# A change to a kernel

A Trainium2 kernel in Tile. Each change is traced through the code before it is run; then its result is given, and at the end why.

## The inputs

From the reference program:

~~~python
D_MODEL = 1024
BATCH = 1
SEQ = 1024
DEPTH = 1
DEC_BATCH = 8
DEC_SEQ = 1
PAST_LEN = 4096
PAGE_SIZE = 128
N_HEADS = 8
HEAD_DIM = 64
D_ATT = N_HEADS * HEAD_DIM
N_IDX_HEADS = 8
IDX_DIM = 64
TOPK_MAX = 256
D_RNN = D_MODEL - D_ATT
N_RNN_BLOCKS = 8
RNN_BLOCK = D_RNN // N_RNN_BLOCKS
CONV_W = 4
LRU_C = 8.0
N_BUCKETS = 32
MAX_DISTANCE = 128
D_FF = 4 * D_MODEL
DN_ALPHA = (2 * DEPTH) ** 0.25
DN_BETA = (8 * DEPTH) ** -0.25
LN_EPS = 1e-5
Q_BLOCK = 128
IN_SIZES = (D_ATT, D_ATT, D_ATT, N_IDX_HEADS * IDX_DIM, IDX_DIM, N_IDX_HEADS, D_RNN, D_RNN)
D_IN = sum(IN_SIZES)
kernel_name = "hymba_dsa_rglru_decoder_step"
_first_inputs = setup_inputs
_narrow_inputs = setup_inputs
~~~

The reference program's inputs, by name, type and shape:

~~~text
x_prompt: float32 [1, 1024, 1024]
x_sample: float32 [8, 1, 1024]
cache_k: float32 [1, 320, 128, 8, 64]
cache_v: float32 [1, 320, 128, 8, 64]
cache_k_idx: float32 [1, 320, 128, 64]
state_h: float32 [1, 8, 512]
state_conv: float32 [1, 8, 3, 512]
page_table: int32 [8, 32]
rel_bias: float32 [32, 8]
w_in: float32 [1, 1024, 3144]
conv_w: float32 [1, 4, 512]
conv_b: float32 [1, 512]
w_a: float32 [1, 8, 64, 64]
b_a: float32 [1, 8, 64]
w_x: float32 [1, 8, 64, 64]
b_x: float32 [1, 8, 64]
lru_lambda: float32 [1, 512]
w_out: float32 [1, 1024, 1024]
ln1_g: float32 [1, 1024]
ln1_b: float32 [1, 1024]
w_up: float32 [1, 1024, 4096]
b_up: float32 [1, 4096]
w_down: float32 [1, 4096, 1024]
b_down: float32 [1, 1024]
ln2_g: float32 [1, 1024]
ln2_b: float32 [1, 1024]
~~~

## The kernel

This version passes the check below. Parts that the changes do not touch are left out, as marked.

~~~python
import math
from contextlib import ExitStack
import numpy as np
import concourse.bass as bass
from concourse import mybir
F32 = mybir.dt.float32
F32R = mybir.dt.float32r
BF = mybir.dt.bfloat16
F16 = mybir.dt.float16
I32 = mybir.dt.int32
U8 = mybir.dt.uint8
U16 = mybir.dt.uint16
# ... lines 13 to 105 left out
def prep(inp):
# ... lines 107 to 136 left out
    for gi, nm in enumerate(("w_a", "w_x")):
# ... lines 138 to 151 left out
    a["ln2"] = np.stack([g["ln2_g"][0], g["ln2_b"][0]], 0)
# ... lines 153 to 177 left out
class Weave:
# ... lines 179 to 190 left out
        self.slots = {k: [0.0] * n for k, n in slots.items()}
# ... lines 192 to 195 left out
    def fire(self, name):
        self.done[name] = self.now
# ... lines 198 to 222 left out
    def run(self, *streams):
# ... lines 224 to 321 left out
def build(tc, I, O, dbg=None, stop=99):
# ... lines 323 to 335 left out
        if dbg is not None and name in dbg:
            SY.dma_start(out=dbg[name], in_=ap)
    with ctx:
        ctx.enter_context(tc.manual_schedule())
        p0 = ctx.enter_context(tc.tile_pool(name="p0", bufs=1))
        mm = ctx.enter_context(tc.tile_pool(name="mm", bufs=4, space=PSUM))
# ... lines 342 to 371 left out
        W = Weave(MARK or (lambda *a: None), mm=4, pr=2, t4=3, kf=4, V4=4, raw=2, kp=4, wh=2, wl=2, u2=2, bm=4, qbc=2, mn=4, ml=6, z=12, mv=2, sd=3, rr=4, rx=2, bst=4,
                  R00=1, R01=1, R10=1, R11=1, B11=1, B21=1, B22=1, T1=1, T2=1, T3=1, T4=1, a0=1, a1=1, a2=1, a3=1, a4=1, a5=1, ra=1, rb=1)
# ... lines 374 to 991 left out
        def g_sel():
# ... lines 993 to 1074 left out
            yield from search(0, L1)
# ... lines 1076 to 1084 left out
            yield from acount(0, L1, "mid")
# ... lines 1086 to 1098 left out
            yield from search(1, L2)
# ... lines 1100 to 1109 left out
            yield from acount(1, L2, "fin")
# ... lines 1111 to 1155 left out
        def g_bias():
# ... lines 1157 to 1170 left out
            def s2():
                SY.dma_start(out=gsc, in_=gtd.unsqueeze(0).to_broadcast([P, H, 384]))
                for h in range(H):
                    W.fire(f"gs{h}")
# ... lines 1175 to 1493 left out
        def g_fill():
            def chain(hf, i):
# ... lines 1496 to 1498 left out
                def ld():
# ... lines 1500 to 1524 left out
                return [_op("SP", 0.06, ld, [tag]), _op("ACT", _a(4 * n), sh, [tag]), _op("DVE|POOL", {"DVE": _d1(4 * n), "POOL": _pt(4 * n)}, sl),
# ... lines 1526 to 1714 left out
        W.run(("w", 4.496, g_w()), ("x", 7.293, g_x()), ("projI", 7.179, g_warm()), ("projI", 3.904, g_proji()), ("idx", 5.454, g_idx()), ("sIdx", 6.037, g_sidx()),
# ... lines 1716 to 1723 left out
        p2 = ctx.enter_context(tc.tile_pool(name="p2", bufs=1))
# ... lines 1725 to 1756 left out
        def g_out():
            def chain(i):
                c0, n = TILES[i]
                b2 = {}
                def ld(hf):
# ... lines 1762 to 1791 left out
                lz = [[_op("SP", 0.06, ld(hf), ["z"]), _op("DMA", _dma(n * 2048))] for hf in range(2)]
# ... lines 1793 to 1812 left out
        def g_ln1():
            def chain(i):
                c0, n = TILES[i]
                b2 = {}
                def a1():
                    for g in range(2):
                        z = zt[g, i][:n]
                        S.activation(out=z, in_=z, func=AF.Identity, scale=b2["sd"][:n, 0:1], bias=b2["sd"][:n, 1:2])
                def t1():
                    b2["tp"] = pr.tile([P, 2, 512], F32, name=nm("pair"), tag="pr")
                    tv = b2["tp"].rearrange("p a (m q) -> p (a m) q", q=P)
                    for m in range(8):
                        T.transpose(tv[:, m, :n], zt[m // 4, i][:n, (m % 4) * P:(m % 4 + 1) * P], ident[:n, :n])
                def x1(eng):
                    def f():
                        if eng == "DVE":
                            b2["x1"] = [mlt("x1", (P, 4, P)) for _ in range(2)]
                        tv = b2["tp"].rearrange("p a (m q) -> p (a m) q", q=P)
                        for m in range(0 if eng == "DVE" else 1, 8, 2):
                            g_, b_ = pv("ln1g")[:, m:m + 1], pv("ln1b")[:, m:m + 1]
                            if eng == "ACT":
                                S.activation(out=b2["x1"][m // 4][:, m % 4, :n], in_=tv[:, m, :n], func=AF.Identity, scale=g_, bias=b_)
                            else:
                                V.tensor_scalar(out=b2["x1"][m // 4][:, m % 4, :n], in0=tv[:, m, :n], scalar1=g_, scalar2=b_, op0=OP.mult, op1=OP.add)
                    return f
                def hi():
                    for q in range(2):
                        S.activation(out=X1H[:, q * 4:q * 4 + 4, c0:c0 + n], in_=b2["x1"][q][:, :, :n], func=AF.Copy)
                def lo():
                    for q in range(2):
                        V.tensor_tensor(out=X1L[:, q * 4:q * 4 + 4, c0:c0 + n], in0=b2["x1"][q][:, :, :n],
                                        in1=X1H[:, q * 4:q * 4 + 4, c0:c0 + n].bitcast(F32), op=OP.subtract)
                    W.fire(f"x1_{i}")
                def al():
                    for q in range(2):
                        G.tensor_scalar(out=MX[:, q * 4:q * 4 + 4, c0:c0 + n], in0=b2["x1"][q][:, :, :n], scalar1=ALPHA, scalar2=1.0,
                                        op0=OP.mult, op1=OP.mult)
                    W.fire(f"mx{i}")
                return norm_ops(b2, lambda g: zt[g, i][:n], n) + [
                    _op("ACT", 1.41, a1, [], ["sd"]), _op("PE", 0.9, t1, ["pr"], ["z", "z"]), _op("DVE", 1.22, x1("DVE"), ["ml", "ml"]),
                    _op("ACT", 1.33, x1("ACT"), [], ["pr"]), _op("ACT", _a(1024), hi), _op("DVE", _d1(1024), lo),
                    _op("POOL", _ps(1024), al, [], ["ml", "ml"])]
            for i in range(9):
                yield f"z0{i}"
                yield f"z1{i}"
                yield chain(i), 2
        NCH = 16
        late, wts, hid = {}, {}, {}
        LAST = [(768, 264), (0, 256), (256, 256), (512, 256)]
        TM = (2, 3)
        ST = range(1, NCH - 1)
        NH = NT // 2
        NG = NH // 2
        UG = [(0, 344), (344, 344), (688, 344)]
        ex, ao, bo, rt_ = {}, {}, {}, {}
        def urows(c, f):
            return wts[0][:, 2 * f], wts[0][:, 2 * f + 1]
        def arow(k):
            return wts[0][:, 4 + k, 0:1024] if k < 4 else ex["a"][:, k - 4, 0:1024]
        def g_mlw():
            def chain(c, i):
                b2 = {}
                def rows():
                    if c in ST:
                        return urows(c, i)
                    return wts[0][:, 2 * i], wts[0][:, 2 * i + 1]
                def l0():
                    if c == 0 and i == 0:
                        wts[0] = p0.tile([P, 8, NT], F32R, name=nm("wm"), tag="XL")
                        wts[NCH - 1] = wts[0]
                    b2["r"] = raw_tile(None if c == 0 else 1 - i % 2 if i < 2 else i % 2)
                    src = I["wup"][2 * c + i] if i < 2 else I["wdown"][2 * c + i - 2]
                    SY.dma_start(out=b2["r"], in_=src.rearrange("p (k m) -> p k m", k=KT))
                    b2["f"] = b2["r"].rearrange("p k m -> p (k m)")
                def l1():
                    S.activation(out=rows()[0][:, 0:1024], in_=b2["f"], func=AF.Copy)
                def l2():
                    gtt(out=rows()[1][:, 0:1024], in0=b2["f"], in1=rows()[0][:, 0:1024].bitcast(F32), op=OP.subtract)
                    W.fire(f"wt{c}{i}")
                rw = "raw" if c == 0 else ("rb", "ra", "ra", "rb")[i]
                return [_op("SP", 0.06, l0, [rw]), _op("DMA", _dma(524288)), _op("ACT", _a(1024), l1), _op("POOL", _pt4(1024), l2, [], [rw])]
            for i in range(4):
                yield chain(0, i), 1
            for i in range(4):
                yield f"wt0{i}"
            for i in range(9):
                yield f"om{i}"
            def l():
                ex["e"] = p0.tile([P, 6, NT], F32, name=nm("ex"), tag="XHa")
                ex["a"] = p0.tile([P, 2, NT], F32R, name=nm("ar"), tag="XHb")
                W.fire("ex")
            yield [_op("SP", 0.01, l)], 1
# ... lines 1905 to 1910 stand in the diff
            for x, i in sorted((((0, 1), 2), ((2, 3), 3)), key=lambda y: last[y[0]]):
                for n in list(prod)[:last[x] + 1]:
                    yield f"P{prod[n]}{NCH - 2}"
                yield chain(NCH - 1, i), 1
            for nme in ("T3", "T4"):
                yield f"P{nme}{NCH - 2}"
            for q in ("11", "12", "21", "22"):
                yield f"c{q}"
            def ld():
                late["t"] = rows8("late", F32)
                for r in range(2):
                    SY.dma_start(out=late["t"][:, r, 0:D], in_=I["ln2"][r:r + 1, :].broadcast_to([P, D]))
            yield [_op("SP", 0.12, ld), _op("DMA", _dma(1 << 20))], 1
        ar = {ST[0] - 1: {"A12": 1, "S1": 2, "S4": 3, "S3": 4, "A11": 0, "S2": 0, "A22": 5}}
        for c in ST:
            o = ar[c - 1]
            ar[c] = {"A22": o["A12"], "S1": o["S1"], "A11": o["S4"], "S4": o["S3"], "S3": o["S2"], "A12": o["A22"], "S2": o["S4"]}
        def AR(nme, c):
            return ar[c][nme]
        def g_mla():
            def chain(c):
# ... lines 1932 to 1937 stand in the diff
                def split_(nme, at, rel=()):
                    row = arow(AR(nme, c))
                    def h():
                        S.activation(out=row[:, 0:512], in_=b2[at], func=AF.Copy)
                    def l():
                        gtt(out=row[:, 512:1024], in0=b2[at], in1=row[:, 0:512].bitcast(F32), op=OP.subtract, parts=2)
                        ao[c, nme] = (row[:, 0:512], row[:, 512:1024])
                        W.fire(f"{nme}{c}")
                    return [_op("ACT", _a(512), h, [f"a{AR(nme, c)}"]), _op("POOL", _pt4(512, 2), l, [], rel)]
                def add(o, x, y, op):
                    return [_op("DVE", _d1(512), lambda: V.tensor_tensor(out=b2[o], in0=b2[x], in1=b2[y], op=op))]
                return ([_op("SP", 0.12, l0, ["ra", "rb"]), _op("DMA", _dma(1048576))] + split_("A22", "22") + add("22", "21", "22", OP.add)
                        + split_("S1", "22") + add("21", "11", "21", OP.subtract) + split_("A11", "11") + add("22", "22", "11", OP.subtract)
                        + add("11", "12", "22", OP.subtract) + split_("S4", "11") + split_("S3", "21", ["rb"])
                        + split_("A12", "12") + split_("S2", "22", ["ra"]))
# ... lines 1953 to 1959 stand in the diff
        BT = {"B11": ("ml", 4), "B21": ("z", 0), "T1": ("z", 2), "B22": ("z", 4), "T3": ("z", 6), "T2": ("z", 8), "T4": ("z", 10)}
        RB = {"B11": "R00", "T1": "R00", "T3": "R01", "B21": "R10", "T4": "R10", "B22": "R11", "T2": "R11"}
        def g_b(nme):
            prod = {"T1": ("R01", "R00"), "T3": ("R11", "R01"), "T2": ("R11", "R00"), "T4": ("R10", "R11")}.get(nme)
            wait = {"B11": ["h00"], "B21": ["h10"], "B22": ["h11"], "T1": ["h01", "bB11"], "T3": ["h11", "h01", "bT1", "bB22"],
                    "T2": ["tT3", "bB22", "bT1"], "T4": ["tT2", "bB21", "bT2"]}[nme]
            rel = {"T3": ["R01"], "T4": ["R10", "R11"], "T2": ["R00"]}.get(nme, [])
            def chain(c):
                R = rt_[c]
                def t(eng):
                    x, y = prod
                    if eng == "DVE":
                        V.tensor_tensor(out=R[RB[nme]], in0=R[x], in1=R[y], op=OP.subtract)
                    else:
                        gtt(out=R[RB[nme]], in0=R[x], in1=R[y], op=OP.subtract, parts=2)
                    W.fire(f"t{nme}{c}")
                def hi():
                    tag, k = BT[nme]
                    bo[c, nme] = (half(tag, k, "bh", F32R), half(tag, k + 1, "bl", F32R))
                    S.activation(out=bo[c, nme][0], in_=R[RB[nme]], func=AF.Copy)
                def lo(eng):
                    h, l = bo[c, nme]
                    if eng == "DVE":
                        V.tensor_tensor(out=l, in0=R[RB[nme]], in1=h.bitcast(F32), op=OP.subtract)
                    else:
                        gtt(out=l, in0=R[RB[nme]], in1=h.bitcast(F32), op=OP.subtract, parts=2)
                    W.fire(f"b{nme}{c}")
                cost = {"DVE": _d1(NH), "POOL": _pt4(NH, 2)}
                return ([_op(BD, cost, t)] if prod else []) + [_op("ACT", _a(NH), hi, [nme]), _op(BD, cost, lo, [], rel)]
            for c in ST:
                if c == 1:
                    yield "dn0"
                for w in wait:
                    yield w + str(c)
                ch = chain(c)
                yield ch, len(ch)
        BD = "DVE|DVE"
        def eacc(k):
            return ex["e"][:, 2 * k:2 * k + 2].rearrange("p r (h c) -> p (r h) c", h=2)
        def g_down():
            def tgt(w, m):
                if w[0] == "E":
                    return eacc(int(w[1]))[:, m]
                r, cc = int(w[0]) - 1, int(w[1]) - 1
                return MX[:, 4 * r + m, cc * NH:(cc + 1) * NH]
            def mms(b2, A, B, c, m):
                def f():
                    b2["pt"] = pr.tile([P, 2, 512], F32, name=nm("pair"), tag="pr")
                    wh, wl = (x[:, m * P:(m + 1) * P] for x in ao[c, A])
                    bh, bl = bo[c, B]
                    for x, (w, b) in enumerate(((wh, bh), (wh, bl), (wl, bh))):
                        for g in range(2):
                            T.matmul(b2["pt"][:, g, 0:NG], w, b[:, g * NG:(g + 1) * NG], start=(x == 0), stop=(x == 2))
                    if m == 3:
                        W.fire(f"P{B}{c}")
                return f
            def acc(b2, w, c, m, last=True):
                def f():
                    o = tgt(w, m).rearrange("p (g c) -> p g c", g=2)
                    src_ = b2["pt"][:, :, 0:NG]
                    if w[0] == "E" and c == ST[0]:
                        V.tensor_copy(out=o, in_=src_)
                    else:
                        V.tensor_tensor(out=o, in0=o, in1=src_, op=OP.add)
                    if c == ST[-1] and m == 3 and last:
                        W.fire(f"d{w}")
                return f
            pe = 6 * _pe(NG)
            dv = _d1(NH)
            def single(c, m, A, B, w):
                b2 = {}
                return [_op("PE", pe, mms(b2, A, B, c, m), ["pr"], [f"a{AR(A, c)}", B] if m == 3 else []),
                        _op("DVE", dv, acc(b2, w, c, m), [], ["pr"])]
            def double(c, m):
                b2 = {}
                return [_op("PE", pe, mms(b2, "S1", "T1", c, m), ["pr"], ["T1"] + [f"a{AR('S1', c)}"] if m == 3 else []), _op("DVE", dv, acc(b2, "22", c, m)),
                        _op("DVE", dv, acc(b2, "12", c, m, False), [], ["pr"])]
            for c in ST:
                for A, B, w in (("A11", "B11", "E0"), ("A12", "B21", "11"), ("S1", "T1", ""), ("S4", "B22", "12"), ("S3", "T3", "E2"), ("S2", "T2", "E1"), ("A22", "T4", "21")):
                    for nme in (A, "b" + B):
                        yield nme + str(c)
                    for m in range(4):
                        yield single(c, m, A, B, w) if w else double(c, m), 1, B_DS
        B_DS = 0.5
        def g_comb():
            def q(r, cc):
                return MX[:, 4 * r:4 * r + 4, cc * NH:(cc + 1) * NH]
            def add(o, x, ev):
                def f(eng):
                    if eng == "DVE":
                        V.tensor_tensor(out=o(), in0=o(), in1=x(), op=OP.add)
                    else:
                        for m in range(4):
                            gtt(out=o()[:, m], in0=o()[:, m], in1=x()[:, m], op=OP.add, parts=2)
                    W.fire(ev)
                return [_op("DVE", _d1(4 * NH), lambda: f("DVE"))]
            e = [lambda k=k: eacc(k) for k in range(3)]
            for waits, ch in ((("dE0", "d11"), add(lambda: q(0, 0), e[0], "c11")), (("dE1",), add(e[1], e[0], "u2")),
                              (("u2", "d12"), add(lambda: q(0, 1), e[1], "c12")), (("u2", "dE2"), add(e[2], e[1], "u3")),
                              (("u3", "d22"), add(lambda: q(1, 1), e[2], "c22")), (("u3", "d21"), add(lambda: q(1, 0), e[2], "c21"))):
                for w in waits:
                    yield w
                yield ch, 1
        def g_mlp():
            def up(c, gi, f):
                c0, n = (GROUPS if c == 0 else UG if c in ST else LAST)[gi]
                b2 = {}
                def m(k0=0, k1=KT):
                    if k0 == 0:
                        b2["ps"] = bank()
                    ps = b2["ps"]
                    if c in ST:
                        uh, ul = urows(c, f)
                    else:
                        uh, ul = wts[c][:, 2 * f], wts[c][:, 2 * f + 1]
                    for k in range(k0, k1):
                        wh = uh[:, k * P:(k + 1) * P]
                        wl = ul[:, k * P:(k + 1) * P]
                        T.matmul(ps[:, :n], wh, X1H[:, k, c0:c0 + n], start=(k == 0), stop=False)
                        T.matmul(ps[:, :n], wh, X1L[:, k, c0:c0 + n], start=False, stop=False)
                        T.matmul(ps[:, :n], wl, X1H[:, k, c0:c0 + n], start=False, stop=(k == KT - 1))
                    if gi == 2 and k1 == KT:
                        W.fire(f"up{c}{f}")
                def pieces():
                    for hf in range(2):
                        a, b = max(c0, hf * NH), min(c0 + n, (hf + 1) * NH)
                        if a < b:
                            yield hf, a, b
                def relu(o, a, b):
                    S.activation(out=o, in_=b2["ps"][:, a - c0:b - c0], func=AF.Relu, bias=pv("bup")[:, 2 * c + f:2 * c + f + 1])
                def sa():
                    R = rt_.setdefault(c, {})
                    for hf, a, b in pieces():
                        key = f"R{f}{hf}"
                        if key not in R:
                            R[key] = half("ml", 2 * f + hf, "r")
                        relu(R[key][:, a - hf * NH:b - hf * NH], a, b)
                def sv():
                    for hf, a, b in pieces():
                        r = rt_[c][f"R{f}{hf}"][:, a - hf * NH:b - hf * NH]
                        V.tensor_tensor(out=r, in0=r, in1=r, op=OP.mult)
                        if b == (hf + 1) * NH:
                            W.fire(f"h{f}{hf}{c}")
                def a1():
                    b2["r"] = mlt("r", (P, 384))
                    relu(b2["r"][:, :n], c0, c0 + n)
                def v1():
                    V.tensor_tensor(out=b2["r"][:, :n], in0=b2["r"][:, :n], in1=b2["r"][:, :n], op=OP.mult)
                def a2():
                    hid[c, gi, f] = (zt_("hh", F32R), zt_("hl", F32R))
                    S.activation(out=hid[c, gi, f][0][:, :n], in_=b2["r"][:, :n], func=AF.Copy)
                def v2():
                    hh, hl = hid[c, gi, f]
                    V.tensor_tensor(out=hl[:, :n], in0=b2["r"][:, :n], in1=hh[:, :n].bitcast(F32), op=OP.subtract)
                    W.fire(f"hid{c}.{gi}{f}")
                if c in ST:
                    x = 0.1 if gi == 1 else 0.0
                    mq = [_op("PE", 6 * _pe(n), lambda k=k: m(k, k + 2), [] if k else ["mm"]) for k in range(0, KT, 2)]
                    return mq + [
                        _op("ACT", _a(n) + x, sa, [f"R{f}{gi}"] if gi < 2 else [], ["mm"]), _op("DVE", _d1(n) + x, sv)]
                mq = [_op("PE", 6 * _pe(n), lambda k=k: m(k, k + 2), [] if k else ["mm"]) for k in range(0, KT, 2)] if c else [_op("PE", 24 * _pe(n), m, ["mm"])]
                return mq + [_op("ACT", _a(n), a1, ["ml"], ["mm"]), _op("DVE", _d1(n), v1),
                        _op("ACT", _a(n), a2, ["z", "z"]), _op("DVE", _d1(n), v2, [], ["ml"])]
            def down(c, gi, m):
                c0, n = (GROUPS if c < NCH - 1 else LAST)[gi]
                b2 = {}
                def mm_():
                    ps = bank()
                    b2["ps"] = ps
                    for f in range(2):
                        wh = wts[c][:, 4 + 2 * f, m * P:(m + 1) * P]
                        wl = wts[c][:, 5 + 2 * f, m * P:(m + 1) * P]
                        hh, hl = hid[c, gi, f]
                        T.matmul(ps[:, :n], wh, hh[:, :n], start=(f == 0), stop=False)
                        T.matmul(ps[:, :n], wh, hl[:, :n], start=False, stop=False)
                        T.matmul(ps[:, :n], wl, hh[:, :n], start=False, stop=(f == 1))
                    if gi == 2 and m == 7:
                        W.fire(f"dn{c}")
                def v():
                    acc = MX[:, m, c0:c0 + n]
                    if c == 0:
                        V.scalar_tensor_tensor(out=acc, in0=b2["ps"][:, :n], scalar=pv("bdown")[:, m:m + 1], in1=acc, op0=OP.add, op1=OP.add)
                    else:
                        V.tensor_tensor(out=acc, in0=acc, in1=b2["ps"][:, :n], op=OP.add)
                    if c == NCH - 1 and m % 4 == 3:
                        W.fire(f"y{gi}{m // 4}")
                return [_op("PE", 6 * _pe(n), mm_, ["mm"], ["z"] * 4 if m == 7 else []), _op("DVE", _d1(n), v, [], ["mm"])]
            def downs(c, gi):
                if c == 0:
                    for i in range(9):
                        if GROUPS[gi][0] <= TILES[i][0] < sum(GROUPS[gi]):
                            yield f"mx{i}"
                else:
                    for q in (("12", "22"), ("11", "21"))[gi]:
                        yield f"c{q}"
                for f in range(2):
                    yield f"hid{c}.{gi}{f}"
# ... lines 2157 to 2162 stand in the diff
                        yield f"x1_{i}"
                for f in range(2):
                    yield f"wt0{f}"
                    yield up(0, gi, f), 1
            for f in range(2):
                yield f"wt0{2 + f}"
            for gi in range(3):
                yield from downs(0, gi)
            for c in ST:
                for f in range(2):
                    yield f"wt{c}{f}"
                    for gi in range(3):
                        yield up(c, gi, f), 4
            c = NCH - 1
            turn["z"], turn["ml"] = 0, 4
            for gi in range(4):
                for f in range(2):
                    for w in ((("PB11", "PB21"), ("PT1",)), (("tT2", "PB22"), ("bT3", "PT3")), (("bT4", "PT2"), ("bT2", "PT4")), ((), ()))[gi][f]:
# ... lines 2181 to 2190 stand in the diff
                c0, n = TILES[i]
                b2 = {}
                def tp(q):
                    return b2["tp"][q] if gi in TM else b2["tp"][:, q, :]
                def tm(q):
                    def f():
                        c, o = NCH - 1, c0 - LAST[gi][0]
                        if q == 0:
                            b2["bst"] = p2.tile([P, 2, 6], F32, name=nm("bst"), tag="bst", bufs=4)
                        b2.setdefault("tp", []).append(bank())
                        cs = slice(q * 512, (q + 1) * 512)
                        for f in range(2):
                            hh, hl = hid[c, gi, f]
                            wh, wl = wts[c][:, 4 + 2 * f, cs], wts[c][:, 5 + 2 * f, cs]
                            T.matmul(tp(q)[:n], hh[:, o:o + n], wh, start=(f == 0), stop=False)
                            if f == 0:
                                for m in range(4):
                                    T.matmul(tp(q)[:n, m * P:(m + 1) * P], MX[:, q * 4 + m, c0:c0 + n], ident, start=False, stop=False)
                            T.matmul(tp(q)[:n], hl[:, o:o + n], wh, start=False, stop=False)
                            T.matmul(tp(q)[:n], hh[:, o:o + n], wl, start=False, stop=(f == 1))
                    return f
                def t1(q):
                    def f():
                        if q == 0:
                            b2["bst"] = p2.tile([P, 2, 6], F32, name=nm("bst"), tag="bst", bufs=4)
                            b2["tp"] = pr.tile([P, 2, 512], F32, name=nm("pair"), tag="pr")
                        for m in range(4):
                            T.transpose(tp(q)[:n, m * P:(m + 1) * P], MX[:, q * 4 + m, c0:c0 + n], ident)
                    return f
                def st(q):
                    def f():
                        V.bn_stats(out=b2["bst"][:n, q, :], in_=tp(q)[:n, :])
                        if q:
                            b2["mv"] = p2.tile([P, 2], F32, name=nm("mv"), tag="mv", bufs=2)
                            V.bn_aggr(out=b2["mv"][:n], in_=b2["bst"][:n])
                    return f
                def a1(q):
                    def f():
                        b2["y"] = late["t"][:, 2 + i % 6, 0:D]
                        S.activation(out=b2["y"][:n, q * 512:(q + 1) * 512], in_=tp(q)[:n, :], func=AF.Identity,
                                     scale=b2["sd"][:n, 0:1], bias=b2["sd"][:n, 1:2])
                    return f
                def aff(q, r):
                    def f(eng):
                        cs = slice(q * 512, (q + 1) * 512)
                        y = b2["y"][:n, cs]
                        (G if eng == "POOL" else V).tensor_tensor(out=y, in0=y, in1=late["t"][:n, r, cs], op=OP.add if r else OP.mult)
                        if r:
                            SY.dma_start(out=O["y"][c0:c0 + n, cs], in_=y)
                    return f
                ops = []
                cost = {"DVE": _d1(512), "POOL": _pt(512)}
                if gi in TM:
                    last = c0 + n == sum(LAST[gi])
                    first = [_op("PE", 2.5, tm(0), ["mm", "bst"]), _op("DVE", 0.6, st(0))]
                    ops = [_op("PE", 2.5, tm(1), ["mm"], ["z"] * 4 if last else [])]
                else:
                    first = [_op("PE", 0.45, t1(0), ["pr", "bst"]), _op("DVE", 0.6, st(0))]
                    ops = [_op("PE", 0.45, t1(1))]
                ops += [_op("DVE", 0.8, st(1), ["mv"], ["bst"])] + norm_ops(b2, None, n)[1:] + [
                    _op("ACT", 0.66, a1(0), [], ["mm"] if gi in TM else []), _op("ACT", 0.66, a1(1), [], ["mm" if gi in TM else "pr", "sd"])]
                for q in range(2):
                    for r in range(2):
                        ops.append(_op({4: E4, 5: E5}.get(i, "DVE|POOL"), cost, aff(q, r)))
                return first, ops
            B_LN = (5.176, 0.5, 6.761, -1.65)
            for gi, (g0, gn) in enumerate(LAST):
                cs = []
                if (gi in TM) != bool(part):
                    continue
                if gi == 0:
                    for e in ("y00", "y01"):
                        yield e
                    for i in (6, 7, 8):
                        yield sum(chain(i, gi), []), 1, B_LN[0]
                    continue
                tiles = [i for i, (t0, tn) in enumerate(TILES) if g0 <= t0 < g0 + gn]
                if gi in TM:
                    for q in ("11", "12", "21", "22"):
                        yield f"c{q}"
                    for f in range(2):
                        yield f"hid{NCH - 1}.{gi}{f}"
                        yield f"wt{NCH - 1}{2 + f}"
                    for i in tiles:
                        first, ops = chain(i, gi)
                        yield first, 1, B_LN[gi]
                        yield ops, 1, B_LN[gi]
                    continue
                for q in range(2):
                    yield f"y{gi}{q}"
                    for i in tiles:
                        if q == 0:
                            cs.append(chain(i, gi))
                            yield cs[-1][0], 2, B_LN[gi]
                        else:
                            yield cs.pop(0)[1], 1, B_LN[gi]
# ... lines 2287 to 2293 stand in the diff
    import concourse.tile as _tile
    from concourse.bass_utils import run_bass_kernel_spmd as _run
    nc = _bacc.Bacc("TRN2", target_bir_lowering=False, num_devices=1)
    arr = prep(inputs)
    I, O, arrays = {}, {}, {}
    for name in _INS:
        a = arr[name]
        arrays["in_" + name] = a
        I[name] = nc.dram_tensor("in_" + name, a.shape, mybir.dt.from_np(a.dtype), kind="ExternalInput").ap()
    for name, shape in OUTS.items():
        O[name] = nc.dram_tensor("out_" + name, shape, F32, kind="ExternalOutput").ap()
    with _tile.TileContext(nc) as tc:
        build(tc, I, O)
    r = _run(nc, [arrays], core_ids=[0])
    return post({name: r.results[0]["out_" + name] for name in OUTS})
~~~

## The check

Each version is built for the chip and then run in the instruction-level simulator with its race detector on. The run must end, and the outputs must be finite and agree with the reference within bounds. A version can fail by a data race, a semaphore race, a deadlock, NaN or inf, wrong values, a read of memory that it has not written, or a refusal by the build. The simulator fills memory that was never written with NaN and refuses most reads of bytes that still belong to an earlier tile. Tile gives a tile its slot at its first write; tiles of one tag take their slots in the order in which the code first writes them, while other ready work may be reordered; a deadlock over slots is found when the kernel is built.

## Change 1, to the kernel above

~~~diff
--- before.py
+++ after.py
@@ -1905,6 +1905,8 @@
             for c in range(1, NCH):
                 for i in range(2):
                     yield f"up{c - 1}{i}"
+                    if c == NCH - 1 and i == 0:
+                        yield f"ld{ST[-1]}"
                     yield chain(c, i), 1
             prod = {"A11": "B11", "A12": "B21", "S1": "T1", "S4": "B22", "S3": "T3", "S2": "T2", "A22": "T4"}
             last = {x: max(list(prod).index(n) for n in prod if ar[NCH - 2][n] in x) for x in ((0, 1), (2, 3))}
@@ -1932,6 +1934,7 @@
                 b2 = {}
                 def l0():
                     b2["a"], b2["b"] = raw_tile(0).rearrange("p k m -> p (k m)"), raw_tile(1).rearrange("p k m -> p (k m)")
+                    W.fire(f"ld{c}")
                     for x, f in (("a", 1), ("b", 0)):
                         SY.dma_start(out=b2[x], in_=I["wdown"][2 * c + f])
                     b2.update({"12": b2["a"][:, 0:512], "22": b2["a"][:, 512:1024], "11": b2["b"][:, 0:512], "21": b2["b"][:, 512:1024]})
@@ -1953,7 +1956,7 @@
             yield "ex"
             yield "dn0"
             for c in ST:
-                if c > 1:
+                if 1 < c < ST[-1]:
                     yield f"wt{c + 1}0"
                 ch = chain(c)
                 yield ch, len(ch)
@@ -2157,6 +2160,7 @@
                 for m in range(8):
                     yield down(c, gi, m), 1, B_DN[gi] if c == NCH - 1 else B_DN[4]
             B_DN = (-1.85, -0.15, -1.15, -1.374, -1.745)
+            tail["downs"] = downs
             for gi in range(3):
                 for i in range(9):
                     if GROUPS[gi][0] <= TILES[i][0] < sum(GROUPS[gi]):
@@ -2181,10 +2185,13 @@
                         yield f"{w}{c - 1}"
                     yield f"wt{c}{f}"
                     yield up(c, gi, f), 4
-                if gi and gi - 1 not in TM:
-                    for f in range(2):
-                        yield f"wt{c}{2 + f}"
-                    yield from downs(c, gi - 1)
+        def g_last():
+            c = NCH - 1
+            for f in range(2):
+                yield f"wt{c}{2 + f}"
+            for gi in range(2):
+                yield from tail["downs"](c, gi)
+        tail = {}
         def g_ln2(part):
             E4, E5 = "DVE|POOL", "DVE|DVE"
             def chain(i, gi):
@@ -2287,7 +2294,7 @@
         W.rebase("z", "ml", "mv", "sd", "bst")
         gz, gs, gm = g_out()
         B_B = 1.0
-        W.run(("mlw", 0.3, g_mlw()), ("out", 1.426, gz), ("out", 3.0, gs), ("out", 0.759, gm), ("ln1", 3.968, g_ln1()), ("mlw", 0.2, g_mla()), *[("mlp", B_B, g_b(x)) for x in ("B11", "B21", "T1", "B22", "T3", "T2", "T4")], ("mlp", 0.5, g_down()), ("mlp", 1.0, g_comb()), ("mlp", -1.091, g_mlp()), ("ln2", 0.274, g_ln2(0)), ("ln2", -0.632, g_ln2(1)))
+        W.run(("mlw", 0.3, g_mlw()), ("out", 1.426, gz), ("out", 3.0, gs), ("out", 0.759, gm), ("ln1", 3.968, g_ln1()), ("mlw", 0.2, g_mla()), *[("mlp", B_B, g_b(x)) for x in ("B11", "B21", "T1", "B22", "T3", "T2", "T4")], ("mlp", 0.5, g_down()), ("mlp", 1.0, g_comb()), ("mlp", -0.3, g_last()), ("mlp", -1.091, g_mlp()), ("ln2", 0.274, g_ln2(0)), ("ln2", -0.632, g_ln2(1)))
 _INS = ["x", "xT", "win", "wout", "wup", "wdown", "bd", "pv", "ln2", "rb", "rbT", "ck", "cv", "cki", "pt", "consts"]
 def kernel(**inputs):
     import concourse.bacc as _bacc
~~~

### Trace

1. The hunks, in order.
 - `g_mlw`: before chain(15,0), the stream also waits for event `ld14`. Touches staging slot `rb` and rows 0 and 1 of `wts[0]`.
 - `g_mla.l0`: fires `ld{c}` after taking `raw_tile(0)` and `raw_tile(1)`.
 - `g_mla` loop: chain(14) no longer waits for `wt150`.
 - `g_mlp`: publishes `downs` as `tail["downs"]`.
 - `g_mlp` tail: removes the waits `wt15{2,3}` and the calls `downs(15,0)` and `downs(15,1)`. New `g_last` makes both calls; `tail = {}` is created.
 - `W.run`: adds `g_last` as a stream with weight -0.3. Touches slots `mm` and `z`, MX, and events `y0*`, `y1*`.

2. Are the new waits circular? Before, chain c of `g_mla` waited for `wt{c+1}0`, so the order on `raw_tile(1)` was mlw(15,0), then mla(14). Now mla(14) comes first and mlw(15,0) waits on `ld14`. The wait `wt150` is gone from mla(14) by `if 1 < c < ST[-1]`, since ST is 1..14 and `ST[-1]` is 14. For c=2, `wt30` is still awaited; for c=13, `wt140`. Event `ld14` is fired by `l0` of chain(14), which needs only `ra` and `rb`. The two edges do not form a loop.

3. Can `ra` be taken wrongly? mla(13) starts after `wt140`, so mlw(14,0) has given `rb` back. mlw(14,1) uses `ra` (`("rb", "ra", "ra", "rb")[i]`, raw tile 0) and waits for `up131`. Suppose mla(14) takes both slots before it. They return at the S3 split (`["rb"]`) and the S2 split (`["ra"]`). Nothing there needs `wt141`. So mla(14) finishes, `ra` returns, mlw(14,1) runs, and up(14,1) follows.

4. In the other order, mlw(14,1) takes `ra` first, waits only on its DMA, ACT and Pool ops, and releases it. mla(14) then loads. mlw(15,0) gets `rb` after the S3 split. Either order is acyclic. Each raw tile has a slot count of one in `W` (`ra=1, rb=1`), so a new raw tile comes after the ops that read the old one.

5. Does the earlier mla(14) overwrite live stationary rows? Each split takes `a{AR(nme, c)}`, and `g_down` releases it with the m=3 product. Rows `4 + k` of `wts[0]`, or `ex["a"]`, are not rows 0..3 used by up weights. mlw(15,0) and (15,1) write rows 0..3 after `up140` and `up141`, as the remaining yields say. mlw(15,2) and (15,3) write rows 4..7 only after the `P..14` events chosen by `last`. That protection is unaltered.

6. Names: `tail` is a local of `build`, set before `W.run` starts any generator. `g_last` first yields `wt152` and `wt153`, fired by the Pool op of mlw(15,2) and (15,3), which need products of c=14, which need up(14) from `g_mlp`. By then `g_mlp` has passed `tail["downs"] = downs`, which stands before its first yields for c=0. `B_DN` is assigned on the line above. No KeyError arises although `g_last` is listed earlier.

7. Does `g_last` make the same calls? The removed code ran for gi=1 and gi=2 (`gi - 1 not in TM`, TM=(2,3)), giving `downs(c, 0)` and `downs(c, 1)`; gi=3 was skipped. `range(2)` gives the same two. The waits on `c12`, `c22` for LAST[0] = cols 768..1031, and on `c11`, `c21` for cols 0..255, live inside `downs`. With NH=516 the half 1 is 516..1031, so the combined sums are complete before `down.v` adds to MX. `hid15.{gi}{f}` is awaited there too, so the hidden tiles exist under their keys before they are read.

8. `y00`, `y01`, `y10`, `y11` are still fired in `v` at m=3 and m=7. ln2(0) therefore transposes MX only after the adds. The MX ranges of gi 2 and 3 are disjoint from those of gi 0 and 1.

9. Slot `z`: count 12, each up(15) chain takes 2. Rotation from `turn["z"] = 0`: (0,0) takes 0-1, (0,1) 2-3, (1,0) 4-5, (1,1) 6-7, (2,0) 8-9, (2,1) 10-11, and (3,0) wraps to 0-1. The first 12 are guarded by `PB21`, `PT1`, `PB22`, `PT3`, `PT2`, `PT4`, which match the BT table. For gi=3, four slots must return. The old stream order put `downs(15,0)` ahead of up(15,3).

10. Now the return can come from g_last (gi=0, at m=7) or from ln2(1) for gi=2 (`["z"] * 4 if last`). If gi=2 returned first, the count would admit (3,0) onto tiles that gi=0 had still to read. Is that reached? Both streams need `wt152`/`wt153`. gi=0 needs `c12`, `c22`; gi=2 needs all four, and `c21` is the last sum in `g_comb`. gi=2 also needs `hid15.2*`, behind `PT4`, then two tiles of two 2.5 us `tm` passes with bank and bn ops. gi=0 needs eight 264-column products. Its weights are -0.3 and -1.85 against -0.632 and 6.761. The sense of the weights in `Weave` is in lines left out, but the dependencies already start gi=0 earlier. The order is likely gi=0 first, not proven.

11. Could up(15,3) block the down that frees it? It holds `mm` only until `a1`, whose release list is `["mm"]`; it then waits for `z` holding one `ml`. Two such chains hold two `ml` of six. down needs `mm` only, so it proceeds. No hold-and-wait cycle.

12. PSUM: `bank()` still goes with an `mm` slot per down, released by the DVE add `v`. The language gives each product its own bank tile, and the first matmul of each group has start set (`start=(f == 0)`), which the Trainium skill's PSUM page requires to clear the written bits over a bank. Interleaving with up pieces is in different tiles, so one group does not clear another's bits.

13. No new operand, dtype or allocation appears, so there is no space or legality question. DMA into MX is not involved; the loads keep their destinations.

14. Weighing: the riskiest new access is gi=3 reusing z 0..3 while gi=0's products read them. It closes on the release `["z"] * 4 if m == 7` coming before ln2(1)'s, which `c21` and the longer `tm` passes favour. The reversed raw order closes on `W.fire(f"ld{c}")` together with the slots `ra`/`rb`. The forecast is a pass, with a remainder for a slot deadlock if the z order turns.

Verdict before the run: it passes the check (chance of passing: 75 in 100).

### Result

The version deadlocked.

~~~text
DeadlockException: Deadlock detected!
Tile hh_2062_15397 (needed by I-15399, InstActivation from kernel.py::2113) is waiting for a slot of tag 'z0' of pool 'p2' (bufs=1); all of that tag's slots are held by hh_2013_15029.
Tile bank_2067_15438 (needed by I-15439, InstMatmult from kernel.py::2136) is waiting for a slot of tag 'mm' of pool 'mm' (bufs=4); all of that tag's slots are held by bank_2057_15355, bank_2060_15374, bank_2061_15390, bank_2066_15430.
If the tiles on a line above must be live at the same time, raise bufs= for their tag or give some of them another tag.
  line 2312, in kernel: with _tile.TileContext(nc) as tc:
~~~

## Trying a fix

Step 10 found it: `hh_2062` is the gi=3 hidden tile (`a2`), wrapped onto `z0`, and `hh_2013` is gi=0's. Another group's returned `z` count admitted it. gi=0's remaining products stand at or behind `bank_2067` (`down`), whose four `mm` holders likely wait on blocked ACT or DVE work.

~~~diff
--- before.py
+++ after.py
@@ -2181,4 +2181,7 @@
             turn["z"], turn["ml"] = 0, 4
             for gi in range(4):
+                if gi == 3:
+                    for e in ("y00", "y01"):
+                        yield e
                 for f in range(2):
                     for w in ((("PB11", "PB21"), ("PT1",)), (("tT2", "PB22"), ("bT3", "PT3")), (("bT4", "PT2"), ("bT2", "PT4")), ((), ()))[gi][f]:
~~~

`y00` and `y01` fire in gi=0's last additions of each half, so up(15,3) cannot claim z0 to z3 before gi=0's products are emitted, whichever group returned its count. gi=0 needs nothing of up(15,3), so the wait closes no cycle, and `g_last` remains a stream of its own. The remaining risk is a shifted emission order that exposes another slot deadlock over `mm`, or a fault hidden by this one around the reordered raw loads. Chance of passing: 83 in 100.

The patched version passed the check.

The pass confirms that gi=3 lacked an order after gi=0; the patched version was not run on a chip. It does not show which group's `z` count came back first, and the try's `likely` on the `mm` holders rests on left-out lines. The helper `zt_`, which places the hidden tiles, is left out too; that gi=3 wraps onto gi=0's tile follows from the count of 12 and from the tag `z0` in the message. The patch cures the fault and keeps `g_last`. It puts all of up(15,3) behind gi=0's additions in the emitted order, though only the claim in `a2` has to follow gi=0's products; an event fired with gi=0's m=7 product would serve too.

## Why change 1 failed

A count of free slots is enough to admit a chain only if the tile that the chain wraps onto is among those that came back; otherwise the last reader of that tile must not have to wait for work queued behind the blocked claim. `Weave` counts `z` without naming tiles, so a release by another group can stand in for gi=0's. The blocked `down` has a later instruction number than the blocked `a2`, so the claim was emitted before gi=0's last products. The rule comes from the code and the message. Before the change, `yield from downs(c, gi - 1)` in `g_mlp` put `downs(15,0)` ahead of `up(15,3,f)` in one stream.

On a chip. The build stops while the instructions are being ordered, so no program exists and nothing reaches a chip.

The trace in hindsight. Step 10 met the fault and argued it away: "the dependencies already start gi=0 earlier". That is earlier readiness, not an order. `g_last` and gi=2 of `g_ln2(1)` both wait for `wt152` and `wt153`, and starting earlier does not mean that all eight downs finish before another group's release. In the failing version gi=3 awaits no event of gi=0, since its wait entry is `((), ())`. Step 9 noted the old stream order and then let it go.

Step 11 is false: "down needs `mm` only, so it proceeds" ignores that `mm` is returned by readers such as `a1`, which can queue behind a blocked `a2` on ScalarE, since `tc.manual_schedule()` keeps each engine's instructions in the order written. Its "No hold-and-wait cycle" looked at `Weave` counts rather than at the real tiles. Step 14's pass rested on step 10's order, though its remainder named the slot deadlock. The patched version passed with the event wait as its only difference, so the reordered raw loads needed no repair for this check.

To carry over. When calls that free rotated slots move to another stream, and the scheduler counts slots without naming them, check that an event, or the order within one stream, still puts the last reader of each tile before the claim that wraps onto it, or that this reader cannot wait for anything behind that claim; a likely order from weights gives neither.
